# A change to a kernel

A Trainium2 kernel in Tile for eight cores. Each change is traced through the code before it is run; then its result is given, and at the end why.

## The inputs

From the reference program:

~~~python
D_MODEL = 1024
BATCH = 1
SEQ = 512
DEPTH = 1
RWKV_HEAD_DIM = 64
RWKV_HEADS = D_MODEL // (2 * RWKV_HEAD_DIM)
RWKV_WIDTH = RWKV_HEADS * RWKV_HEAD_DIM
DECAY_LORA = 64
ICLR_LORA = 64
GATE_LORA = 128
GN_EPS = 64e-5
N_DIR = 2
DA_HEAD_DIM = 64
DA_HEADS = D_MODEL // (4 * DA_HEAD_DIM)
DA_V_DIM = 2 * DA_HEAD_DIM
DA_QK_WIDTH = DA_HEADS * 2 * DA_HEAD_DIM
DA_V_WIDTH = DA_HEADS * DA_V_DIM
SUBLN_EPS = 1e-5
Q_BLOCK = 128
ROPE_THETA = 500000.0
ROPE_DIM = DA_HEAD_DIM // 4
D_FF = 4 * D_MODEL
PLE_DIM = 256
N_BRANCH = 2
RMS_EPS = 1e-6
RWKV_COLS = 3 * RWKV_WIDTH + N_DIR * DECAY_LORA + N_DIR * ICLR_LORA + GATE_LORA
DA_COLS = 2 * DA_QK_WIDTH + DA_V_WIDTH
GATE_COLS = N_BRANCH * D_MODEL
IN_COLS = RWKV_COLS + DA_COLS + GATE_COLS
kernel_name = "hybrid_rwkv7_diffattn_gated_encoder"
~~~

## The kernel

This version passes the check below. Parts that the changes do not touch are left out, as marked.

~~~python
import math
import numpy as np
import ml_dtypes
from concourse import mybir
import concourse.bass as bass
ALU = mybir.AluOpType
AF = mybir.ActivationFunctionType
BF = mybir.dt.bfloat16
F32 = mybir.dt.float32
ALL = ("core_a", "core_b", "hbm")
G8 = [list(range(8))]
def input_shard_spec():
    return {
        "x": (None, ALL, None),
        "p": (None, None, ALL, None),
        "rwkv_w0": (None, None, ALL),
        "rwkv_w2": (None, None, None, ALL),
        "rwkv_a0": (None, None, ALL),
        "rwkv_a2": (None, None, None, ALL),
        "rwkv_g2": (None, None, ALL),
        "rwkv_k_k": (None, ALL),
        "rwkv_k_a": (None, ALL),
        "rwkv_r_k": (None, ALL, None),
        "rwkv_ln_w": (None, ALL),
        "rwkv_ln_b": (None, ALL),
        "w_ff1": (None, None, ALL),
        "w_ff2": (None, ALL, None),
    }
def _consts():
    b16 = ml_dtypes.bfloat16
    ident = np.eye(128, dtype=np.float32)
    part = np.arange(128)
    d, s = part // 64, part % 64
    t = np.arange(64)
    S, T = s[:, None], t[None, :]
    D = d[:, None]
    strict = np.where(D == 0, S < T, S > T).astype(np.float32)
    incl = np.where(D == 0, S <= T, S >= T).astype(np.float32)
    m4 = np.concatenate([strict, incl, strict, incl], axis=1)
    lv, lvt = [], []
    for l in (1, 2, 4, 8, 16, 32):
        same = (S // (2 * l)) == (T // (2 * l))
        lo = same & ((S // l) % 2 == 1) & ((T // l) % 2 == 0)
        hi = same & ((S // l) % 2 == 0) & ((T // l) % 2 == 1)
        lv.append(np.where(D == 0, lo, hi))
        lvt.append(np.where(D == 0, hi, lo))
    ml = np.concatenate(lv, axis=1).astype(np.float32)
    mlt1 = lvt[0].astype(np.float32)
    eye2 = (S == T).astype(np.float32)
    blk = (d[:, None] == d[None, :]).astype(np.float32)
    rot = np.zeros((128, 128), np.float32)
    for o in (0, 64):
        for i in range(8):
            rot[o + i, o + i + 8] = -1.0
            rot[o + i + 8, o + i] = 1.0
    pos = np.arange(512, dtype=np.float32)
    inv = 500000.0 ** (-np.arange(0, 16, 2, dtype=np.float32) / 16)
    ang = pos[None, :] * inv[:, None]
    cosT = np.ones((128, 512), np.float32)
    sinT = np.zeros((128, 512), np.float32)
    for o in (0, 64):
        sc = 0.125 if o == 0 else 1.0
        cosT[o:o + 64] *= sc
        for h in (0, 8):
            cosT[o + h:o + h + 8] = np.cos(ang) * sc
            sinT[o + h:o + h + 8] = np.sin(ang) * sc
    one = np.ones((128, 128), np.float32)
    pieces = dict(ident=ident, m4=m4, ml=ml, mlt1=mlt1, eye2=eye2, blk=blk, rotT=rot.T, cosT=cosT, sinT=sinT, one=one)
    offs, cur, arrs = {}, 0, []
    for k, a in pieces.items():
        offs[k] = (cur, a.shape[1])
        cur += a.shape[1]
        arrs.append(a)
    big = np.concatenate(arrs, axis=1).astype(b16)
    scanm = np.ones((128, 512), np.float32)
    scanm[:64, 0::64] = 0.0
    scanm[64:, 63::64] = 0.0
    return big, offs, scanm.astype(b16)
def kernel(tc, ins, outs):
    nc = tc.nc
    PE, V, A, P, SP = nc.tensor, nc.vector, nc.scalar, nc.gpsimd, nc.sync
    ds = bass.ds
    pid = nc.partition_id()
    big, offs, scanm_np = _consts()
    big_d = nc.inline_tensor(big)
    scanm_d = nc.inline_tensor(scanm_np)
    CE = math.exp(-0.5)
    with tc.sbuf_pool(name="sb", bufs=1) as sb, tc.psum_pool(name="ps", bufs=1) as pp:
        GROUPS = {
            "s0": ("loA", "hA"), "s1": ("hT", "f2_0"), "s2": ("w_gtb", "w_ff"), "s6": ("w_rw", "w_pg"), "s7": ("w_out", "fin"),
            "b0": ("thw", "lnv", "x1"), "b1": ("lw", "x2"), "b2": ("I_", "x3"), "b4": ("junk", "oo"),
            "d0": ("twd", "dq", "x1g"), "d1": ("tha", "n1_sq"), "d2": ("na", "x2g"), "d3": ("kf", "n2_sq"), "d4": ("sqk", "rv", "sq3"),
            "d5": ("dgk", "x3g"), "d6": ("kT", "mg"), "d7": ("warm", "mb"), "d8": ("prk",), "d10": ("e3", "yo"),
            "d11": ("sgd",), "f0": ("AM", "f1"), "f1": ("PTs", "fR0"), "t1": ("t1", "lno"), "t2": ("t2", "oR"),
            "zu": ("xn", "ZU"), "g0": ("ZR", "f2_1"), "g1": ("ZV", "f2_2"), "gg2": ("Vt", "f2_3"), "wd8": ("w_do", "dgo"), "gg3": ("NBt", "fR2"), "gg4": ("KTt", "fR3"),
        }
        TAGS = {n: g for g, ns in GROUPS.items() for n in ns}
        ROT = {"Xr": 4, "Tmr": 4, "Umr": 4, "pe": 4, "u": 2, "dm": 4}
        def T(name, shape, dt=BF, rot=None):
            if rot:
                return sb.tile(shape, dt, name=name, tag=rot, bufs=ROT[rot])
            return sb.tile(shape, dt, name=name, tag=TAGS.get(name, name))
        def PS(tag, shape=(128, 512), dt=F32):
            return pp.tile(list(shape), dt, name="ps_" + tag, tag=tag, bufs={"r": 5, "o": 3}[tag])
        def nosync(after, before):
            tc.add_manual_dep(after.ins, before.ins.name,
                              mybir.DependencyInfo(mybir.DependencyClass.NoSync, mybir.DependencyReason.DATA), reason="order")
        tanhs = []
        def ld(dst, src, eng=SP):
            return eng.dma_start(out=dst, in_=src)
        def after(later, first):
            tc.add_manual_dep(later.ins, first.ins.name,
                              mybir.DependencyInfo(mybir.DependencyClass.Sync, mybir.DependencyReason.DATA), reason="queue")
            return later
        ET = mybir.EngineType
        with tc.manual_schedule(engines={ET.PE, ET.DVE, ET.Activation, ET.SP}):
            warm = T("warm", [128, 512])
            V.memset(warm[:], 0.0)
            psw = PS("o")
            for i in range(9):
                PE.matmul(psw[:], warm[:, 0:128], warm[:], start=True, stop=True)
            cst = T("cst", [128, big.shape[1]])
            pa = T("pa", [15, 128])
            pa2 = T("pa2", [24, 128])
            pb = T("pb", [15, 64])
            w_rw = T("w_rw", [128, 8, 832])
            w_lora, w_k, w_rv = w_rw[:, :, 0:384], w_rw[:, :, 384:448], w_rw[:, :, 448:576]
            w_qk, w_dv = w_rw[:, :, 576:704], w_rw[:, :, 704:832]
            wv = ins["w_in"][0].rearrange("(k p) f -> p k f", p=128)
            mup, mun = ins["shift_mu_prev"], ins["shift_mu_next"]
            x_own = T("x_own", [64, 1024])
            w2b = T("w2b", [128, 128])
            a2b = T("a2b", [128, 128])
            w2s = T("w2s", [128, 64])
            a2s = T("a2s", [128, 64])
            g2 = T("g2", [128, 64])
            ld(x_own[:], ins["x"][0])
            ld(cst[:, 0:128], big_d[:, 0:128], A)
            ld(pa[0:8, :], ins["norm_mix"][0].rearrange("(a b) -> a b", b=128), A)
            ld(pb[0:3, :], mup[0, 0:1536].rearrange("(a b) -> a b", b=512)[:, ds(pid * 64, 64)])
            ld(pb[3:6, :], mun[0, 0:1536].rearrange("(a b) -> a b", b=512)[:, ds(pid * 64, 64)])
            ld(pb[6:8, :], ins["rwkv_w0"][0])
            ld(pb[8:10, :], ins["rwkv_a0"][0])
            ld(w_lora, wv[:, :, 1536:1920])
            for i, nme in enumerate(("rwkv_k_k", "rwkv_k_a", "rwkv_ln_w", "rwkv_ln_b")):
                ld(pb[10 + i:11 + i, :], ins[nme][0:1, :])
            ld(pb[14:15, :], ins["rwkv_r_k"][0, 0:1, :])
            ld(pa[14:15, :], ins["da_subln_w"][0:1, :])
            ld(w_k, wv[:, :, ds(pid * 64 + 512, 64)])
            ld(w_rv[:, :, 0:64], wv[:, :, ds(pid * 64, 64)])
            ld(pa[8:11, :], mup[0, 1536:1920].rearrange("(a b) -> a b", b=128), P)
            ld(pa[11:14, :], mun[0, 1536:1920].rearrange("(a b) -> a b", b=128), P)
            ld(w2s[:], ins["rwkv_w2"][0].rearrange("d r c -> (d r) c"), P)
            ld(a2s[:], ins["rwkv_a2"][0].rearrange("d r c -> (d r) c"), P)
            C = {k: cst[:, o:o + n] for k, (o, n) in offs.items()}
            ident = C["ident"]
            nhalf = T("nhalf", [128, 4], F32)
            V.memset(nhalf[:], -0.5)
            neg1 = T("neg1", [128, 1], F32)
            V.memset(neg1[:], -1.0)
            V.memset(w2b[:], 0.0)
            V.memset(a2b[:], 0.0)
            ones = T("ones", [128, 128])
            V.memset(ones[:], 1.0)
            ones32 = T("ones32", [64, 128], F32)
            V.memset(ones32[:], 1.0)
            Pst = T("Pst", [128, 8, 64])
            V.memset(Pst[0:64, 0, :], 0.0)
            V.memset(Pst[64:128, 7, :], 0.0)
            m64 = T("m64", [64, 64])
            V.memset(m64[:], 1.0 / 64)
            m1024 = T("m1024", [128, 128])
            V.memset(m1024[:], 1.0 / 1024)
            m128 = T("m128", [128, 128])
            V.memset(m128[:], 1.0 / 128)
            scanm = T("scanm", [128, 512])
            V.memset(scanm[:], 1.0)
            V.memset(scanm[:, 0::64], 0.0)
            E1 = T("E1", [128, 8, 65])
            V.memset(E1[:, :, 0:1], 1.0)
            V.memset(E1[:, :, 64:65], 1.0)
            def pad(name, M=128):
                u = T(name, [128, 514], rot="u")
                V.memset(u[0:M, 0:1], 0.0)
                V.memset(u[0:M, 513:514], 0.0)
                return u
            u_k, u_rv = pad("u_k", 64), pad("u_rv")
            ss = T("ss", [64, 1], F32)
            rs = T("rs", [64, 1], F32)
            junk = T("junk", [64, 1024])
            A.activation(junk[:], x_own[:], AF.Square, accum_out=ss[:])
            V.tensor_scalar(ss[:], ss[:], 1.0 / 1024, 1e-6, op0=ALU.mult, op1=ALU.add)
            P.tensor_tensor(rs[:], ss[:], nhalf[0:64, 0:1], op=ALU.pow)
            ps = PS("o", (128, 8), BF)
            PE.transpose(ps[:], pa[0:8, :], ident[0:8, 0:8])
            gmix = T("gmix", [128, 8], F32)
            V.tensor_copy(gmix[:], ps[:])
            epsc = T("epsc", [128, 4], F32)
            V.memset(epsc[:, 0:1], 64e-5)
            V.memset(epsc[:, 1:2], 1e-6)
            V.memset(epsc[:, 2:3], 1e-5)
            xn = T("xn", [64, 1024])
            V.tensor_scalar(xn[:], x_own[:], rs[:], None, op0=ALU.mult)
            ps = PS("r", (128, 512), BF)
            for k in range(8):
                PE.transpose(ps[:, k * 64:(k + 1) * 64], xn[:, k * 128:(k + 1) * 128], ident[0:64, 0:64])
            hO = T("hO", [128, 8, 64])
            V.tensor_tensor(hO[:], ps[:].rearrange("p (k f) -> p k f", k=8),
                            gmix[:].unsqueeze(2).to_broadcast([128, 8, 64]), op=ALU.mult)
            hT = T("hT", [128, 8, 512])
            loA = T("loA", [128, 8, 192])
            lo = T("lo", [128, 192])
            with tc.collective(replica_groups=G8, shared_outs=[hT[:], loA[:]], sems=2) as cc:
                r0, r1 = cc.sems
                i0 = cc.remote_dma_broadcast_einops(hT[:], hO[:].rearrange("p k f -> p (k f)"), remote_sem=r0, repeat="R p f -> S p R f")
                ps = PS("r", (128, 192))
                for j in range(3):
# ... lines 218 to 220 left out
                lo_ev = A.copy(lo[:], ps[:])
                i1 = cc.remote_dma_broadcast_einops(loA[:], lo[:], remote_sem=r1, repeat="R p f -> S p R f")
                cc.wait_inc(r0, i0, acquire=[hT[:]])
                cc.wait_inc(r1, i1, acquire=[loA[:]])
            hTv = hT[:].rearrange("p r (k t) -> p r k t", k=8)
            loV = loA[:].rearrange("p r (j t) -> p r j t", j=3)
            head = pid // 2
            after(ld(w_rv[:, :, 64:128], wv[:, :, ds(pid * 64 + 1024, 64)]), lo_ev)
            ld(w_qk[:, :, 0:64], wv[:, :, ds(pid * 64 + 1920, 64)])
            ld(w_qk[:, :, 64:128], wv[:, :, ds(pid * 64 + 2432, 64)])
            ld(w_dv, wv[:, :, ds(head * 128 + 2944, 128)])
            ld(cst[:, 128:], big_d[:, 128:])
# ... lines 233 to 235 left out
            def wload(name, cols, k=8, src=None):
                t = T(name, [128, k, cols])
                ld(t[:], src)
                return t
# ... lines 240 to 258 left out
            ps = PS("o", (128, 56), BF)
            PE.transpose(ps[:, 0:15], pa[:], ident[0:15, 0:15])
            PE.transpose(ps[0:64, 40:55], pb[:], ident[0:15, 0:15])
            PE.transpose(ps[64:128, 40:55], pb[:], ident[0:15, 0:15])
# ... lines 263 to 273 left out
            MUP = {"wd": 8, "ad": 9, "gd": 10, "r": 40, "k": 41, "v": 42}
            MUN = {"wd": 11, "ad": 12, "gd": 13, "r": 43, "k": 44, "v": 45}
            KK, KA, LNW, LNB, RK, SUB, GF, GP, GO = 50, 51, 52, 53, 54, 14, 0, 8, 16
# ... lines 277 to 289 left out
            def cols(nm, sl):
                return (c0[sl, C0[nm]:C0[nm] + 1], pc[sl, MUP[nm]:MUP[nm] + 1], pc[sl, MUN[nm]:MUN[nm] + 1])
            def diag3(nm, base=None):
                out = []
                for j, col in enumerate(cols(nm, slice(0, 128))):
                    t = T(f"dg_{nm}{j}", [128, 128])
                    V.tensor_scalar(t[:], (ident if base is None else base[:]), col, None, op0=ALU.mult)
                    out.append(t[:])
                return out
            def diag_dup(nm):
                out = []
                for j, col in enumerate(cols(nm, slice(0, 64))):
                    t = T(f"dg_{nm}{j}", [64, 128])
                    V.tensor_scalar(t[:].rearrange("p (a b) -> p a b", a=2),
                                    ident[0:64, 0:64].unsqueeze(1).to_broadcast([64, 2, 64]), col, None, op0=ALU.mult)
                    out.append(t[:])
                return out
# ... lines 307 to 323 left out
            def proj_mm(ps, w, ks, M=128):
                for k in ks:
                    PE.matmul(ps[0:M, :].rearrange("p (r t) -> p r t", r=8), w[:, k, :], hTv[:, :, k, :],
                              start=(k == 0), stop=(k == 7))
            def shift(u, mats, rows, ps):
                for j, o in enumerate((1, 0, 2)):
                    PE.matmul(ps, mats[j], u[rows, o:o + 512], start=(j == 0), stop=(j == 2))
            def shift_lo(j, mats, tag="r"):
                ps = PS(tag)
                pv = ps[:].rearrange("p (r t) -> p r t", r=8)
                PE.matmul(pv, mats[0], loV[:, :, j, :], start=True, stop=False)
                PE.matmul(pv[:, :, 1:64], mats[1], loV[:, :, j, 0:63], start=False, stop=False)
                PE.matmul(pv[:, 1:8, 0:1], mats[1], loV[:, 0:7, j, 63:64], start=False, stop=False)
                PE.matmul(pv[:, :, 0:63], mats[2], loV[:, :, j, 1:64], start=False, stop=False)
                PE.matmul(pv[:, 0:7, 63:64], mats[2], loV[:, 1:8, j, 0:1], start=False, stop=True)
                return ps
            def ch(t):
                return t[:].rearrange("p (n c) -> p n c", n=8)
# ... lines 342 to 371 left out
            I_ = T("I_", [128, 512], F32)
# ... lines 373 to 382 left out
            WC = T("WC", [128, 8], F32)
# ... lines 384 to 392 left out
            ZR = T("ZR", [128, 8, 2, 64])
# ... lines 394 to 410 left out
            def quads(h):
                for j in range(4):
                    for lo_, hi in ((0, 64), (64, 128)):
                        yield j, h * 4 + j, lo_, hi, slice(j * 64, j * 64 + 64)
            def each():
                for n in range(8):
                    for d in range(2):
                        yield n, d * 64, d * 64 + 64
            def c4(ap):
                return ap.rearrange("p (n c) -> p n c", n=4)
            def bc(c, n=8):
                return c.unsqueeze(1).to_broadcast([128, n, 64])
            eye = C["eye2"]
            strict, incl = C["m4"][:, 0:64], C["m4"][:, 64:128]
            AB = T("AB", [128, 8, 64])
# ... lines 426 to 436 left out
            def seed(h):
                hs = slice(h * 4, h * 4 + 4)
                pA, pB = pAB[h]
                V.tensor_tensor(AB[:, hs], c4(pA[:]), bc(strict, 4), op=ALU.mult)
                V.tensor_tensor(Tm[:, hs], c4(pB[:]), bc(C["ml"][:, 0:64], 4), op=ALU.mult)
                V.tensor_tensor(Tm[:, hs], Tm[:, hs], bc(eye, 4), op=ALU.add)
                V.transpose(Um[:, hs].rearrange("p n c -> p (n c)"), Tm[:, hs].rearrange("p n c -> p (n c)"))
# ... lines 444 to 460 left out
            AM = T("AM", [128, 8, 3, 64])
            ZV = T("ZV", [128, 8, 2, 64])
# ... lines 463 to 468 left out
            S = {}
            def flat(t):
                return t[:].rearrange("p n c -> p (n c)")
            def f_r():
                for h in hv:
                    P.tensor_tensor(ZR[h, :, 1, :], ch(rT)[h], iv[hv.index(h)], op=ALU.mult)
                P.tensor_tensor(prk[:], rT[:], kd[:], op=ALU.mult)
            def f_q():
                proj_mm(ps_q, w_qk, range(7, 8))
                A.copy(qk[:], ps_q[:])
            def f_rope():
                ps = PS("o")
                PE.matmul(ps[:], C["rotT"], qk[:], start=True, stop=True)
                V.tensor_tensor(t2[:], ps[:], C["sinT"], op=ALU.mult)
                P.tensor_tensor(t1[:], qk[:], C["cosT"], op=ALU.mult)
                P.tensor_tensor(qr[:], t1[0:64, :], t2[0:64, :], op=ALU.add)
                P.tensor_tensor(kr[:], t1[64:128, :], t2[64:128, :], op=ALU.add)
            def f_dv(ks):
                def f():
                    if ks[0] == 0:
                        S["dv"] = PS("o")
                    proj_mm(S["dv"], w_dv, ks)
                    if ks[-1] == 7:
                        A.copy(vdT[:], S["dv"][:])
                return f
            def f_dvt():
                ps = PS("r", (128, 512), BF)
                for tt in range(4):
                    PE.transpose(ps[:, tt * 128:tt * 128 + 128], vdT[:, tt * 128:tt * 128 + 128], ident)
                V.tensor_copy(vd[:].rearrange("p a b -> p (a b)"), ps[:])
            def f_am(i, src, idx, mask):
                def f():
                    ps = PS("r")
                    for n, lo_, hi in each():
                        PE.matmul(ps[lo_:hi, n * 64:n * 64 + 64], src[lo_:hi, n * 64:n * 64 + 64], ZR[lo_:hi, n, idx, :],
                                  start=True, stop=True)
                    V.tensor_tensor(AM[:, :, i, :], ch(ps), bc(mask), op=ALU.mult)
                return f
            def f_vt():
                ps = PS("r")
                for n, lo_, hi in each():
                    PE.matmul(ps[lo_:hi, n * 64:n * 64 + 64], vT[:, n * 64:n * 64 + 64], cen[:], start=True, stop=True)
                A.copy(flat(Vt), ps[:])
            def f_tr(dst, src):
                def f():
                    ps = PS("r", (128, 512), BF)
                    for n, lo_, hi in each():
                        PE.transpose(ps[lo_:hi, n * 64:n * 64 + 64], src(n, lo_, hi), ident[lo_:hi, lo_:hi])
                    A.copy(dst, ch(ps))
                return f
            def f_akv():
                ps = PS("r")
                for n, lo_, hi in each():
                    PE.matmul(ps[lo_:hi, n * 64:n * 64 + 64], AM[lo_:hi, n, 1, :], Vt[lo_:hi, n, :], start=True, stop=True)
                A.copy(ZV[:, :, 1, :], ch(ps))
            def f_gd(_):
                S["g"] = shift_lo(2, dg["gd"], "o")
            def f_sgd():
                A.activation(sgd[:], S["g"][:], AF.Tanh, scale=0.5)
                P.tensor_scalar(sgd[:], sgd[:], 0.5, 0.5, op0=ALU.mult, op1=ALU.add)
            def f_g2():
                ps = PS("r")
                PE.matmul(ps[0:64, :], g2[:], sgd[:], start=True, stop=True)
                A.copy(gT[:], ps[0:64, :])
            def f_bon():
                ps = PS("o")
                PE.matmul(ps[0:64, :], rkw[:], prk[:], start=True, stop=True)
                V.tensor_tensor(bon[:], ps[0:64, :], vT[:], op=ALU.mult)
            def f_sc(qt):
                def f():
                    S["s", qt] = PS("o")
                    PE.matmul(S["s", qt][:], qr[:, qt * 128:qt * 128 + 128], kr[:], start=True, stop=True)
                return f
            def f_mx(qt):
                def f():
                    mx = S["x", qt] = T(f"mx{qt}", [128, 1], F32)
                    V.reduce_max(mx[:], S["s", qt][:], axis=mybir.AxisListType.X)
                    V.tensor_scalar(mx[:], mx[:], -1.0, None, op0=ALU.mult)
                return f
            def f_ex(qt):
                def f():
                    pe = S["p", qt] = T(f"pe{qt}", [128, 512], rot="pe")
                    sm = S["m", qt] = T(f"sm{qt}", [128, 1], F32)
                    A.activation(pe[:], S["s", qt][:], AF.Exp, bias=S["x", qt][:], accum_out=sm[:])
                return f
            def f_nm(qt, eng=P):
                def f():
                    sm = S["m", qt]
                    V.reciprocal(sm[:], sm[:])
                    dm = S["d", qt] = T(f"dm{qt}", [128, 128], rot="dm")
                    eng.tensor_scalar(dm[:], ident, sm[:], None, op0=ALU.mult)
                return f
            def f_tp(qt, cp=None):
                def f():
                    ps = PS("r")
                    for kt_ in range(4):
                        PE.matmul(ps[:, kt_ * 128:kt_ * 128 + 128], S["p", qt][:, kt_ * 128:kt_ * 128 + 128], S["d", qt][:],
                                  start=True, stop=True)
                    (cp or A.copy)(PTs[:, :, qt * 128:qt * 128 + 128], ps[:].rearrange("p (a b) -> p a b", a=4))
                return f
            gates = T("gates", [128, 16, 64])
            GS = {}
            def f_gate(w, hf, i0, i1):
                def f():
                    if i0 == 0:
                        GS[hf] = PS("o")
                    ps = GS[hf]
                    for i in range(i0, i1):
                        m, k = i // 8, i % 8
                        PE.matmul(ps[:, m * 64:m * 64 + 64], w[:, k, m * 128:m * 128 + 128], hO[:, k, :], start=(k == 0), stop=(k == 7))
                    if i1 == 64 and hf:
                        f_gt(hf)
                return f
            def f_gt(hf):
                A.activation(gates[:, hf * 8:hf * 8 + 8].rearrange("p m t -> p (m t)"), GS[hf][:], AF.Tanh, scale=0.5)
            pph = T("pph", [128, 512])
            def f_pph():
                ps = PS("o", (128, 128), BF)
                for k in range(2):
                    PE.transpose(ps[:, k * 64:k * 64 + 64], p_own[:, k * 128:k * 128 + 128], ident[0:64, 0:64])
                pT = T("pT", [128, 128])
                A.copy(pT[:], ps[:])
                ps = PS("o")
                for m in range(8):
                    for k in range(2):
                        PE.matmul(ps[:, m * 64:m * 64 + 64], w_pp[:, k, m * 128:m * 128 + 128], pT[:, k * 64:k * 64 + 64],
                                  start=(k == 0), stop=(k == 1))
                A.activation(pph[:], ps[:], AF.Copy, scale=0.5)
# ... lines 597 to 599 left out
            def f_pc2():
                ps = PS("o", (128, 24), BF)
                PE.transpose(ps[:], pa2[:], ident[0:24, 0:24])
                V.tensor_copy(pc2[:], ps[:])
            def pre_ln():
                A.preload_act_table_set("natural_log_exp_and_others")
            def f_lam():
                nosync(P.tensor_tensor(lt[:], lam4[:, 0::2, :], lam4[:, 1::2, :], op=ALU.mult), kt_op)
                V.reduce_sum(ls[:, 0:2], lt[:], axis=mybir.AxisListType.X)
                A.activation(ls[:, 0:2], ls[:, 0:2], AF.Exp)
                P.tensor_tensor(ls[:, 2:3], ls[:, 1:2], ls[:, 0:1], op=ALU.subtract)
                P.tensor_scalar(ls[:, 3:4], ls[:, 2:3], -0.2, None, op0=ALU.add)
            def gb(i0, i1):
                return f_gate(w_gtb, 1, i0, i1)
            def ga(i0, i1):
                return f_gate(w_gta, 0, i0, i1)
# ... lines 616 to 628 left out
            def pflat(ap):
                return ap.rearrange("p n c -> p (n c)")
            for li in range(1, 6):
                for h in range(2):
                    Tc = Th[h]
                    X = T(f"X{li}_{h}", [128, 4, 64], rot="Xr")
# ... lines 635 to 643 left out
                    for f in fills[(li - 1) * 2 + h]:
                        f()
                    src, lhs = (Tc, Uc) if li < 5 else (Uc, X)
                    psn = PS("r", (128, 256))
                    PE.matmul(psn[:], ident, pflat(src), start=True, stop=False)
                    for j, n, lo_, hi, cs in quads(h):
                        rhs = X[lo_:hi, j, :] if li < 5 else Uc[lo_:hi, j, :]
                        PE.matmul(psn[lo_:hi, cs], lhs[lo_:hi, j, :], rhs, start=False, stop=(j == 3))
                    Tn = T(f"Tm{li}_{h}", [128, 4, 64], rot="Tmr")
                    A.copy(Tn[:], c4(psn[:]))
                    if li < 5:
                        Th[h] = Tn[:]
                    else:
                        Uh[h] = Tn[:]
            f_mx(0)()
            ZU = T("ZU", [128, 8, 2, 64])
            for q in range(2):
# ... lines 661 to 666 left out
                if q:
                    A.copy(ZU[:, q * 4:q * 4 + 4].rearrange("p n a b -> p (n a b)"), ps[:])
                else:
                    V.tensor_copy(ZU[:, q * 4:q * 4 + 4].rearrange("p n a b -> p (n a b)"), ps[:])
            f_sc(1)()
# ... lines 672 to 678 left out
            GT = T("GT", [128, 8, 64])
            V.tensor_tensor(GT[:], ch(psg), bc(eye), op=ALU.add)
            psh = PS("r")
            for n, lo_, hi in each():
                i = (7 - n) if lo_ else n
                if i < 7:
                    PE.matmul(psh[lo_:hi, i * 64:i * 64 + 64], NBt[lo_:hi, n, :], ZU[lo_:hi, n, 1, :], start=True, stop=False)
                    PE.matmul(psh[lo_:hi, i * 64:i * 64 + 64], KTt[lo_:hi, n, :], Vt[lo_:hi, n, :], start=False, stop=True)
            H = T("H", [128, 7, 64])
# ... lines 688 to 691 left out
            QT = T("QT", [128, 8, 64])
            def f_qt():
                S["q"] = PS("r")
                for n, lo_, hi in each():
                    PE.matmul(S["q"][lo_:hi, n * 64:n * 64 + 64], ZU[lo_:hi, n, 0, :], AM[lo_:hi, n, 0, :], start=True, stop=True)
            def f_qt2():
                V.tensor_tensor(QT[:], ch(S["q"]), ZR[:, :, 1, :], op=ALU.add)
            oT = T("oT", [128, 512])
            def f_pv(qt):
                if qt == 0:
                    S["o"] = PS("o")
                cs = slice(qt * 128, qt * 128 + 128)
                for kt_ in range(4):
                    PE.matmul(S["o"][:, cs], vd[:, kt_, :], PTs[:, kt_, cs], start=(kt_ == 0), stop=(kt_ == 3))
                if qt == 3:
                    A.copy(oT[:], S["o"][:])
# ... lines 708 to 711 left out
            def f_y(*ns):
                def f():
                    if "y" not in S:
                        S["y"] = PS("r")
                    for n in ns:
                        o = S["y"][0:64, n * 64:n * 64 + 64]
                        PE.matmul(o, ZU[:, n, 1, :], AM[:, n, 0, :], start=True, stop=False)
                        PE.matmul(o, Vt[:, n, :], AM[:, n, 2, :], start=False, stop=False)
                        PE.matmul(o, Pst[:, n, :], QT[:, n, :], start=False, stop=True)
                return f
# ... lines 722 to 731 left out
            for i in range(7):
                if i == 0:
                    ph = psh[:, 0:64]
                else:
                    psh = PS("r", (128, 64))
                    for lo_, hi, n in ((0, 64, i), (64, 128, 7 - i)):
# ... lines 738 to 740 left out
                if i < 6:
                    V.tensor_scalar(Pse[:, i + 1, :], ph, WC[:, i:i + 1], None, op0=ALU.mult)
                    P.tensor_copy(Pst[0:64, i + 1, :], Pse[0:64, i + 1, :])
                    P.tensor_copy(Pst[64:128, 6 - i, :], Pse[64:128, i + 1, :])
                else:
                    V.tensor_scalar(Pst[0:64, 7, :], ph[0:64], WC[0:64, i:i + 1], None, op0=ALU.mult)
                    V.tensor_scalar(Pst[64:128, 0, :], ph[64:128], WC[64:128, i:i + 1], None, op0=ALU.mult)
# ... lines 748 to 756 left out
            PE.matmul(ps[0:64, :], m64[:], dq[:], start=True, stop=True)
            lnv = T("lnv", [64, 512], F32)
            A.activation(lnv[:], ps[0:64, :], AF.Ln, bias=epsc[0:64, 0:1])
            rv = T("rv", [64, 512])
            A.activation(rv[:], lnv[:], AF.Exp, scale=-0.5)
            f_nm(3, V)()
            f_tp(2, V.tensor_copy)()
            f_pv(0)
            f_tp(3)()
            f_pv(1)
            f_pv(2)
            ga(0, 12)()
            f_pv(3)
            oR = T("oR", [128, 8, 64])
            yR = T("yR", [64, 8, 64])
            with tc.collective(replica_groups=G8, shared_outs=[oR[:], yR[:]], sems=2) as cc:
                io = cc.remote_dma_broadcast_einops(oR[:], oT[:].rearrange("p (s f) -> p s f", s=8), remote_sem=cc.sems[0], rearrange="R p S f -> S p R f")
                yo = T("yo", [64, 512])
                V.tensor_tensor(yo[:], psy[0:64, :], rv[:], op=ALU.mult)
                V.scalar_tensor_tensor(yo[:], yo[:], pc[0:64, LNW:LNW + 1], bon[:], op0=ALU.mult, op1=ALU.add)
                yo_ev = V.scalar_tensor_tensor(yo[:], yo[:], pc[0:64, LNB:LNB + 1], gT[:], op0=ALU.add, op1=ALU.mult)
                iy = cc.remote_dma_broadcast_einops(yR[:], yo[:].rearrange("p (s f) -> p s f", s=8), remote_sem=cc.sems[1], rearrange="R p S f -> S p R f")
                cc.wait_inc(cc.sems[0], io, acquire=[oR[:]])
                cc.wait_inc(cc.sems[1], iy, acquire=[yR[:]])
            od = T("od", [128, 4, 64])
            V.scalar_tensor_tensor(od[:], oR[:, 1::2, :], ls[:, 3:4], oR[:, 0::2, :], op0=ALU.mult, op1=ALU.add)
            oq = T("oq", [128, 256])
            odf = od[:].rearrange("p a b -> p (a b)")
            V.tensor_tensor(oq[:], odf, odf, op=ALU.mult)
            ga(12, 64)()
            ps = PS("o")
            PE.matmul(ps[:, 0:256], m128[:], oq[:], start=True, stop=True)
            lno = T("lno", [128, 256], F32)
            A.activation(lno[:], ps[:, 0:256], AF.Ln, bias=epsc[:, 2:3])
            A.activation(lno[:], lno[:], AF.Exp, scale=-0.5)
            A.preload_act_table_set("exp_and_others")
            f_gt(0)
            yP = T("yP", [128, 4, 64])
            V.tensor_copy(yP[0:64], yR[:, 0::2, :])
            yo_ev = V.tensor_copy(yP[64:128], yR[:, 1::2, :])
            after(ld(w_f2, ins["w_ff2"][0].rearrange("(k p) f -> p k f", p=128)), yo_ev)
            on = T("on", [128, 4, 64])
            V.scalar_tensor_tensor(on[:].rearrange("p a b -> p (a b)"), odf, hp[:, 4:5], lno[:], op0=ALU.mult, op1=ALU.mult)
            psro = PS("r")
            for m in range(8):
                for k in range(4):
                    PE.matmul(psro[:, m * 64:m * 64 + 64], w_ro[:, k, m * 128:m * 128 + 128], yP[:, k, :], start=(k == 0), stop=(k == 3))
            gv = gates[:].rearrange("p m t -> p (m t)")
            def sc_f1(ks):
                for k in ks:
                    V.tensor_scalar(w_f1[:, k, :], w_f1[:, k, :], pc2[:, GF + k:GF + k + 1], None, op0=ALU.mult)
            sc_f1(range(0, 4))
            mg = T("mg", [128, 512])
            mb = T("mb", [128, 512])
            for h in range(2):
                ps = PS("r", (128, 256))
                hs = slice(h * 256, h * 256 + 256)
                for m in range(4):
                    for k in range(4):
                        c = (h * 4 + m) * 128
                        PE.matmul(ps[:, m * 64:m * 64 + 64], w_do[:, k, c:c + 128], on[:, k, :], start=(k == 0), stop=(k == 3))
                V.scalar_tensor_tensor(mb[:, hs], gv[:, 512 + h * 256:768 + h * 256], 1.0, ps[:], op0=ALU.add, op1=ALU.mult)
                V.scalar_tensor_tensor(mg[:, hs], gv[:, hs], 1.0, psro[:, hs], op0=ALU.add, op1=ALU.mult)
                V.tensor_tensor(mg[:, hs], mg[:, hs], mb[:, hs], op=ALU.add)
            f_pph()
            def small_mm(w, rhs):
                ps = PS("r")
                for m in range(8):
                    for k in range(8):
                        PE.matmul(ps[:, m * 64:m * 64 + 64], w[:, k, m * 128:m * 128 + 128], rhs[:, k * 64:k * 64 + 64],
                                  start=(k == 0), stop=(k == 7))
                return ps
            def gcol(c):
                return pc2[:, c:c + 8].unsqueeze(2).to_broadcast([128, 8, 64])
            def bt(t):
                return t[:].unsqueeze(1).to_broadcast([128, 8, 64])
            x1 = T("x1", [128, 512], F32)
            x1g = T("x1g", [128, 512])
            hA = T("hA", [128, 4, 8, 128])
            with tc.collective(replica_groups=G8, shared_outs=[hA[:]], sems=4) as cc:
                incs = []
                for q in range(4):
                    ps = PS("o", (128, 128))
                    hs = slice(q * 128, q * 128 + 128)
                    for m in range(2):
                        c = (q * 2 + m) * 128
                        for k in range(8):
                            PE.matmul(ps[:, m * 64:m * 64 + 64], w_out[:, k, c:c + 128], mg[:, k * 64:k * 64 + 64],
                                      start=(k == 0), stop=(k == 7))
                    x1g_ev = V.scalar_tensor_tensor(x1g[:, hs], ps[:], 0.5, xT[:, hs], op0=ALU.mult, op1=ALU.add)
                    incs.append(cc.remote_dma_broadcast_einops(hA[:, q], x1g[:, hs], remote_sem=cc.sems[q], repeat="R p f -> S p R f"))
                    A.activation(x1[:, hs], ps[:], AF.Copy, scale=0.5)
                for q in range(4):
                    cc.wait_inc(cc.sems[q], incs[q], acquire=[hA[:, q]])
            sc_f1(range(4, 8))
            V.tensor_tensor(x1[:], x1[:], xT[:], op=ALU.add)
            sq1 = T("n1_sq", [128, 512])
            A.activation(sq1[:], x1[:], AF.Square)
            w_pg = T("w_pg", [128, 8, 1024])
            after(ld(w_pg[:], ins["w_ple_gate"][0].rearrange("(k p) f -> p k f", p=128)), x1g_ev)
            hAv = hA[:].rearrange("p h r (k t) -> p h r k t", k=2)
            f1 = T("f1", [128, 4, 512])
            pf = [PS("r") for m in range(4)]
            for hf in range(4):
                for m in range(4):
                    for k in range(2):
                        PE.matmul(pf[m][:].rearrange("p (r t) -> p r t", r=8), w_f1[:, hf * 2 + k, m * 128:m * 128 + 128],
                                  hAv[:, hf, :, k, :], start=(hf == 0 and k == 0), stop=(hf == 3 and k == 1))
            for m in range(4):
                A.activation(f1[:, m, :], pf[m][:], AF.Relu)
                V.tensor_tensor(f1[:, m, :], f1[:, m, :], f1[:, m, :], op=ALU.mult)
            dgo = T("dgo", [128, 8, 128])
            for k in range(8):
                V.tensor_scalar(dgo[:, k, :], ident, pc2[:, GO + k:GO + k + 1], None, op0=ALU.mult)
            PCS = [(0, 4), (4, 6), (6, 7), (7, 8)]
            fR = [T(f"fR{i}", [128, 8, (b - a) * 64]) for i, (a, b) in enumerate(PCS)]
            f2 = [T(f"f2_{i}", [128, 8, b - a, 64]) for i, (a, b) in enumerate(PCS)]
            with tc.collective(replica_groups=G8, shared_outs=[t[:] for t in fR], sems=4) as cc:
                incs = []
                for i, (a, b) in enumerate(PCS):
                    for m in range(a, b):
                        ps = PS("o" if m % 2 else "r")
                        V.tensor_scalar(w_pg[:, m, :], w_pg[:, m, :], pc2[:, GP + m:GP + m + 1], None, op0=ALU.mult)
                        for k in range(4):
                            f_mm = PE.matmul(ps[:], w_f2[:, k, m * 128:m * 128 + 128], f1[:, k, :], start=(k == 0), stop=(k == 3))
                        if m == 1:
                            ps1 = PS("o", (128, 64))
                            for k in range(8):
                                PE.matmul(ps1[:], m1024[:], sq1[:, k * 64:k * 64 + 64], start=(k == 0), stop=(k == 7))
                            r2 = T("r2", [128, 64], F32)
                            V.tensor_scalar(r2[:], ps1[:], 1e-6, None, op0=ALU.add)
                            V.reciprocal(r2[:], r2[:])
                        if m % 2:
                            A.copy(f2[i][:, :, m - a, :], ch(ps))
                        else:
                            V.tensor_copy(f2[i][:, :, m - a, :], ch(ps))
                    incs.append(cc.remote_dma_broadcast_einops(fR[i][:], f2[i][:].rearrange("p s m t -> p s (m t)"),
                                                               remote_sem=cc.sems[i], rearrange="R p S f -> S p R f"))
                for i in range(4):
                    cc.wait_inc(cc.sems[i], incs[i], acquire=[fR[i][:]])
            x2g = T("x2g", [128, 512])
            x2 = T("x2", [128, 512], F32)
            x2p = T("x2p", [128, 512])
            sq2 = T("n2_sq", [128, 512])
            def v4(ap):
                return ap.rearrange("p (m t) -> p m t", m=4)
            psx = [PS("o", (128, 256)) for _ in range(2)]
            for i, (a, b) in enumerate(PCS):
                for r in range(8):
                    mm = PE.matmul(psx[a // 4][:, (a % 4) * 64:(a % 4 + b - a) * 64], ident, fR[i][:, r, :], start=(r == 0), stop=(r == 7))
                    if r == 0:
                        nosync(mm, f_mm)
            ps2 = PS("o", (64, 4))
            pg = [PS("r", (128, 256)) for _ in range(2)]
            for h in range(2):
                hs = slice(h * 256, h * 256 + 256)
                V.tensor_tensor(v4(x2[:, hs]), v4(psx[h][:]), r2[:].unsqueeze(1).to_broadcast([128, 4, 64]), op=ALU.mult)
                V.tensor_tensor(x2g[:, hs], x2[:, hs], x1[:, hs], op=ALU.add)
                A.activation(sq2[:, hs], x2g[:, hs], AF.Square)
                P.tensor_tensor(x2p[:, hs], x2g[:, hs], pph[:, hs], op=ALU.add)
            for h in range(2):
                for mh in range(2):
                    for m in range(4):
                        for k in range(h * 4, h * 4 + 4):
                            c = (mh * 4 + m) * 128
                            PE.matmul(pg[mh][:, m * 64:m * 64 + 64], w_pg[:, k, c:c + 128], x2g[:, k * 64:k * 64 + 64],
                                      start=(k == 0 and m == 0), stop=(k == 7 and m == 3))
                    if mh == 0:
                        for k in range(h * 4, h * 4 + 4):
                            PE.matmul(ps2[:, 0:1], sq2[:, k * 64:k * 64 + 64], m1024[:, 0:1], start=(k == 0), stop=(k == 7))
            lr1 = T("lr1", [64, 1], F32)
            V.tensor_scalar(lr1[:], ps2[:, 0:1], 1e-6, None, op0=ALU.add)
            P.tensor_tensor(lr1[:], lr1[:], nhalf[0:64, 0:1], op=ALU.pow)
            lrd = T("lrd", [64, 64], F32)
            V.tensor_scalar(lrd[:], ident[0:64, 0:64], lr1[:], None, op0=ALU.mult)
            ps = PS("o", (128, 64))
            PE.matmul(ps[:], ones32[:], lrd[:], start=True, stop=True)
            lr = T("lr", [128, 64], F32)
            A.copy(lr[:], ps[:])
            tg = T("tg", [128, 512])
            x3 = T("x3", [128, 512])
            sq3 = T("sq3", [128, 512])
            ps3 = PS("o", (64, 4))
            pt = [PS("r", (64, 512)) for _ in range(2)]
            hss = [slice(0, 256), slice(256, 512)]
            for mh, hs in enumerate(hss):
                V.tensor_tensor(v4(tg[:, hs]), v4(pg[mh][:]), lr[:].unsqueeze(1).to_broadcast([128, 4, 64]), op=ALU.mult)
                A.activation(tg[:, hs], tg[:, hs], AF.Tanh, scale=0.5)
            for mh, hs in enumerate(hss):
                V.tensor_tensor(tg[:, hs], tg[:, hs], pph[:, hs], op=ALU.mult)
                V.tensor_tensor(x3[:, hs], tg[:, hs], x2p[:, hs], op=ALU.add)
                A.activation(sq3[:, hs], x3[:, hs], AF.Square)
                for k in range(mh * 4, mh * 4 + 4):
                    PE.matmul(ps3[:, 0:1], sq3[:, k * 64:k * 64 + 64], m1024[:, 0:1], start=(k == 0), stop=(k == 7))
                for k in range(4):
                    PE.matmul(pt[mh][:, k * 128:k * 128 + 128], x3[:, (mh * 4 + k) * 64:(mh * 4 + k) * 64 + 64], dgo[:, mh * 4 + k, :], start=True, stop=True)
            r3 = T("r3", [64, 1], F32)
            V.tensor_scalar(r3[:], ps3[:, 0:1], 1e-6, None, op0=ALU.add)
            P.tensor_tensor(r3[:], r3[:], nhalf[0:64, 0:1], op=ALU.pow)
            oo = T("oo", [64, 2, 512])
            fin = T("fin", [64, 2, 8, 512])
            with tc.collective(replica_groups=G8, shared_outs=[fin[:]], sems=2) as cc:
                V.tensor_scalar(oo[:, 0, :], pt[0][:], r3[:], None, op0=ALU.mult)
                A.activation(oo[:, 1, :], pt[1][:], AF.Copy, scale=r3[:])
                incs = [cc.remote_dma_broadcast_einops(fin[:, h], oo[:, h], remote_sem=cc.sems[h], repeat="R p f -> S p R f") for h in range(2)]
                for h in range(2):
                    cc.wait_inc(cc.sems[h], incs[h], acquire=[fin[:, h]])
            ov = outs[0][0].rearrange("(r t) (h f) -> t h r f", r=8, h=2)
            for h in range(2):
                SP.dma_start(out=ov[:, h], in_=fin[:, h])
~~~

## The check

Each version is built for the chip and then run in the instruction-level simulator with its race detector on. The run must end, and the outputs must be finite and agree with the reference within bounds. A version can fail by a data race, a semaphore race, a deadlock, NaN or inf, wrong values, a read of memory that it has not written, or a refusal by the build. The simulator fills memory that was never written with NaN and refuses most reads of bytes that still belong to an earlier tile. Tile gives a tile its slot at its first write; tiles of one tag take their slots in the order in which the code first writes them, while other ready work may be reordered; a deadlock over slots is found when the kernel is built. The race detector takes semaphore waits and drains, with what follows from them, as order. Queue order serves between TensorE's matmuls and transposes, except in the row-tile case below; on another engine it does not order a compute instruction's write after an earlier compute instruction's read, whatever the distance. It also counts as data races, when nothing orders them, two engines on one PSUM bank and 32-partition quadrant, reads included; two matmuls from different row tiles of one tiling mode into one bank and quadrant; and two Pool instructions in which different Q7 cores both read or both write the same 16 partitions, the cores being counted from each operand's start partition. A wait on an engine's compute instruction covers its earlier compute instructions. Most reads of SBUF or PSUM bytes last written under another tensor's name are refused, padding included.

## Change 1, to the kernel above

~~~diff
--- before.py
+++ after.py
@@ -3,12 +3,17 @@
 import ml_dtypes
 from concourse import mybir
 import concourse.bass as bass
+from concourse.kernels.custom_comms.operand import get_peer_info
+from concourse.libnrt import PhysicalAddress, logical_to_physical_core_id
 ALU = mybir.AluOpType
 AF = mybir.ActivationFunctionType
 BF = mybir.dt.bfloat16
 F32 = mybir.dt.float32
 ALL = ("core_a", "core_b", "hbm")
 G8 = [list(range(8))]
+def _rid_pnc(logical, arm):
+    pa = PhysicalAddress.from_phys(logical_to_physical_core_id(logical, arm.node_id_4))
+    return pa.rid, pa.pnc
 def input_shard_spec():
     return {
         "x": (None, ALL, None),
@@ -954,13 +959,27 @@
             V.tensor_scalar(r3[:], ps3[:, 0:1], 1e-6, None, op0=ALU.add)
             P.tensor_tensor(r3[:], r3[:], nhalf[0:64, 0:1], op=ALU.pow)
             oo = T("oo", [64, 2, 512])
-            fin = T("fin", [64, 2, 8, 512])
+            fin = T("fin", [64, 2, 7, 512])
             with tc.collective(replica_groups=G8, shared_outs=[fin[:]], sems=2) as cc:
                 V.tensor_scalar(oo[:, 0, :], pt[0][:], r3[:], None, op0=ALU.mult)
                 A.activation(oo[:, 1, :], pt[1][:], AF.Copy, scale=r3[:])
-                incs = [cc.remote_dma_broadcast_einops(fin[:, h], oo[:, h], remote_sem=cc.sems[h], repeat="R p f -> S p R f") for h in range(2)]
+                ov = outs[0][0].rearrange("(r t) (h f) -> t h r f", r=8, h=2)
                 for h in range(2):
-                    cc.wait_inc(cc.sems[h], incs[h], acquire=[fin[:, h]])
-            ov = outs[0][0].rearrange("(r t) (h f) -> t h r f", r=8, h=2)
-            for h in range(2):
-                SP.dma_start(out=ov[:, h], in_=fin[:, h])
+                    SP.dma_start(out=ov[:, h, 0], in_=oo[:, h])
+                for arm in tc.SwitchCoreId([mybir.EngineType.Pool, mybir.EngineType.SP], n=512):
+                    rank = arm.logical % 8
+                    first = arm.logical - rank
+                    def place(lg):
+                        return PhysicalAddress(arm.pa.node_id, *_rid_pnc(lg, arm))
+                    if rank:
+                        to = get_peer_info(arm.pa, place(first))
+                        for h in range(2):
+                            cc.remote_dma(fin[:, h, rank - 1], oo[:, h], remote_sem=cc.sems[h],
+                                          pid=to.peer_pid, routing_id=to.peer_routing_id, dma_engine_mask=to.peer_dma_mask)
+                    else:
+                        cc.wait_entry_barrier(synchronizes=[fin[:]])
+                        inc = sum(get_peer_info(place(first + r), arm.pa).peer_dma_mask.bit_count() for r in range(1, 8))
+                        for h in range(2):
+                            cc.wait_inc(cc.sems[h], inc, acquire=[fin[:, h]])
+                        for h in range(2):
+                            SP.dma_start(out=ov[:, h, 1:8], in_=fin[:, h])
~~~

### Trace

1. The hunks, in the diff's order.
 - The imports add `get_peer_info`, `PhysicalAddress` and `logical_to_physical_core_id`. `_rid_pnc` maps a logical core to a routing id and a physical core.
 - `fin` shrinks from [64, 2, 8, 512] to [64, 2, 7, 512], still under tag `s7`.
 - The final broadcast and its two waits on every core go away.
 - `ov` moves into the collective. Every core now stores `oo[:, h]` to `ov[:, h, 0]`.
 - A per-core switch on Pool and SP is added. Seven ranks send `oo` to rank 0; rank 0 passes an entry barrier, waits and stores `ov[:, h, 1:8]`.

2. Space. Tag `s7` holds `w_out` and `fin`. `w_out` has no printed allocation, but `w_out[:, k, c:c + 128]` with k to 7 and c to 896 needs 8 × 1024 bf16 = 16384 bytes. The old `fin` took 2·8·512·2 = 16384 bytes and the new one takes 14336. The slot does not grow.

3. Index map. A sender of rank 1 writes `fin[:, h, 0]`, rank 4 writes `fin[:, h, 3]`, and rank 7 writes `fin[:, h, 6]`. Rank 0 stores `fin[:, h]`, shape [64, 7, 512], to `ov[:, h, 1:8]`, also [64, 7, 512]. Row block r receives slot r−1, which came from rank r. With "(r t)" and r=8, block r is rows 64r to 64r+63. The first slot, a middle slot and the last all map correctly on rank 0, and `ov[:, h, 0]` receives rank 0's own `oo`.

4. Could a slot of `fin` on rank 0 be read before it is written? All seven slots per half are written by seven different senders, and the read follows `cc.wait_inc(cc.sems[h], inc, acquire=[fin[:, h]])`. Both halves wait before either store, so no eighth slot is left unwritten and read; the shrunken shape closes that.

5. Semaphore count. Each sender issues one transfer per h with `dma_engine_mask=to.peer_dma_mask`, where `to = get_peer_info(arm.pa, place(first))`. Rank 0 computes `get_peer_info(place(first + r), arm.pa).peer_dma_mask.bit_count()` for r = 1..7. The argument order is source then destination on both sides, so the same pair gives the same mask. The Trainium skill's DMA page says each participating engine posts one increment and that only the full count means all data landed; a sum of mask bits over seven senders has that form. With sixteen-bit masks it would be 112, with four-bit masks 28. The 64 partitions divide by either.

6. Could one half's increments satisfy the other half's wait? Half 0 goes to `cc.sems[0]` and half 1 to `cc.sems[1]`. Both waits require the complete sum from all seven peers, so no partial mixture reaches the total early. No second round uses these semaphores in this collective.

7. Could a sender write rank 0's `fin` while `w_out` is still being read there? The two share `s7`, and PE reads `w_out` in the x1 collective. `fin` is named in `shared_outs`. Causality also helps: a sender's `oo` needs `pt`, hence `fR`, which includes rank 0's f2 pieces. Those come from f1, which reads `hA`; its q=3 piece on rank 0 is `x1g`, computed from the last `w_out` matmuls. Every sender therefore follows rank 0's last read of `w_out` by data flow.

8. Removed waits. Ranks 1 to 7 no longer wait for arrivals. Nothing is sent to them and they do not read `fin` afterwards, so no wait of theirs guards a live access. Can rank 0 hang? It waits for seven senders, and each takes `if rank:` and issues both halves. Senders do not wait for a payload from rank 0 in this step, so no cycle of payload waits appears.

9. Ordering of `oo`. V writes half 0 from `pt[0]` and A writes half 1 from `pt[1]`. The SP stores and the remote sends only read `oo`, and two readers do not conflict. The dependencies on V and A are tracked, so SP and Pool wait for them. The two halves use different `pt` tiles, hence different banks.

10. Do the DRAM stores overlap on rank 0? `ov[:, h, 0]` covers rows 0–63; `ov[:, h, 1:8]` covers rows 64–511. With h splitting the columns, the four stores are disjoint. Every source is SBUF and no DMA operand is in PSUM.

11. What do ranks 1 to 7 leave in their own output? Each puts its own `oo` in rows 0–63 and writes nothing in rows 64–511. The earlier code filled all rows on every core. If all eight copies are compared, this gives NaN in those rows. The printed code gives a spec only for inputs, and the check does not say whose output copy is compared. The question stays open, and no line closes it.

12. Builder behaviour. `SwitchCoreId` over `n=512` with Pool and SP covers the engines of the sends and stores, provided the collective calls use those two. Arms derive `first = arm.logical - rank`, so every group of eight is self-contained. The Trainium skill does not say how the switch is built, and no printed line shows a refusal.

13. Weighing. On rank 0 the shapes, counts, slot reuse and row map all agree, and no local race or hang appears. The riskiest new access is the remote write into `fin` on rank 0, closed by the entry barrier and by the data chain of step 7; the read is closed by `cc.wait_inc(..., inc, ...)`. The main remaining risk is step 11, which would turn up as NaN on the other cores. Rank 0's output is complete, so a gather to one core is expected to serve, and a pass is forecast with moderate confidence.

Verdict before the run: it passes the check (chance of passing: 62 in 100).

### Result

The version passed the check.

## Why change 1 passed

A near version read memory that it had not written, or went out of bounds:

~~~text
concourse.bass_interp.WorkerFailure: Worker process crashed during simulation: 2 (exit code 1), 6 (exit code 1), 7 (exit code 1)
Worker 2 raised RuntimeError: Attempt to read data for sbuf tensor fin_1909 (id: 210) accessed memory that's potentially conflicting with
- w_out_276 (line 107, id: 47)
(The other workers' errors are in this exception's `raised`, and on stderr.)
~~~

From that version to this one:

~~~diff
--- before.py
+++ after.py
@@ -964,5 +964,8 @@
                 V.tensor_scalar(oo[:, 0, :], pt[0][:], r3[:], None, op0=ALU.mult)
                 A.activation(oo[:, 1, :], pt[1][:], AF.Copy, scale=r3[:])
-                for arm in tc.SwitchCoreId([mybir.EngineType.Pool], n=512):
+                ov = outs[0][0].rearrange("(r t) (h f) -> t h r f", r=8, h=2)
+                for h in range(2):
+                    SP.dma_start(out=ov[:, h, 0], in_=oo[:, h])
+                for arm in tc.SwitchCoreId([mybir.EngineType.Pool, mybir.EngineType.SP], n=512):
                     rank = arm.logical % 8
                     first = arm.logical - rank
@@ -979,7 +982,4 @@
                         for h in range(2):
                             cc.wait_inc(cc.sems[h], inc, acquire=[fin[:, h]])
-            ov = outs[0][0].rearrange("(r t) (h f) -> t h r f", r=8, h=2)
-            for h in range(2):
-                SP.dma_start(out=ov[:, h, 0], in_=oo[:, h])
-            for h in range(2):
-                SP.dma_start(out=ov[:, h, 1:8], in_=fin[:, h])
+                        for h in range(2):
+                            SP.dma_start(out=ov[:, h, 1:8], in_=fin[:, h])
~~~

The place most likely to break is the store of `fin`. On ranks 1 to 7 nobody writes `fin`: each sender's payload lands on rank 0. The bytes of tag `s7` there still belong to `w_out`. So a read of `fin` is sound only on rank 0, and only after the counts arrive.

The near version stood `SP.dma_start(out=ov[:, h, 1:8], in_=fin[:, h])` after the switch, on every core. Worker 2's message names this: a read of `fin_1909` met bytes "potentially conflicting with" `w_out_276`; workers 6 and 7 crashed too, their text not printed.

The passing version moves that store into the `else:` arm and adds `mybir.EngineType.SP` to the switch, so only rank 0 issues it. There `cc.wait_inc(cc.sems[h], inc, acquire=[fin[:, h]])` makes the arm's later reads of `fin[:, h]` wait for that arm's announced count; the call itself holds no engine. Seven senders fill slots 0 to 6, all that the store reads.

The rule, that most reads of bytes last written under another tensor's name are refused, comes from the check and the message.

On a chip. No chip run of this version is shown, and a pass in the simulator leaves that open.

The trace in hindsight. The forecast was right. Step 4 decided it on rank 0, and step 8 gave the other half: ranks 1 to 7 "do not read `fin` afterwards".

Step 4's "both halves wait before either store" is false: `cc.wait_inc` executes nothing, and the store of `fin[:, 0]` does not wait for the count of `fin[:, 1]`.

Step 11's "this gives NaN in those rows" is unsupported, since the stated NaN fill is not shown for the output copies; the pass settles that incomplete copies on ranks 1 to 7 do not fail this check. Step 12's doubt about the switch is settled for the build. Step 2 inferred the shape of `w_out` from its indexing, as its allocation is left out.

To carry over. When a broadcast from every core to every core becomes a gather to one core, check that every read of the receive buffer sits in the arm of the core that receives; elsewhere nothing arrives in it, and here its slot still holds the earlier tile of that tag.
